# A change to a kernel

A Trainium2 kernel in Tile for eight cores. Each change is traced through the code before it is run; then its result is given, and at the end why.

## The inputs

From the reference program:

~~~python
D_MODEL = 1024
BATCH = 1
SEQ = 256
DEPTH = 2
GRID_W = 64
CTX_LEN = 256
N_MOD = 9
D_FF = 2816
GLA_HEADS = 4
GLA_DK = 64
GLA_DV = 128
GLA_GATE_RANK = 16
GLA_TAU = 16.0
GLA_CHUNK = 64
FOURIER_GROUPS = 4
FOURIER_CH = 128
MLA_HEADS = 8
MLA_NOPE = 64
MLA_ROPE = 32
MLA_V = 64
MLA_Q_RANK = 384
MLA_KV_RANK = 256
ROPE_BASE = 10000.0
Q_BLOCK = 128
N_BRANCH = 3
BRANCH_W = 512
EPS = 1e-6
IN_SPLIT = (
    ('gla_q', GLA_HEADS * GLA_DK),
    ('gla_k', GLA_HEADS * GLA_DK),
    ('gla_v', GLA_HEADS * GLA_DV),
    ('gla_g', GLA_HEADS * GLA_DV),
    ('gla_a_f', GLA_GATE_RANK),
    ('gla_a_b', GLA_GATE_RANK),
    ('fourier', FOURIER_GROUPS * FOURIER_CH),
    ('mla_cq', MLA_Q_RANK),
    ('mla_ckv', MLA_KV_RANK),
    ('mla_kr', MLA_ROPE),
    ('gates', N_BRANCH * D_MODEL),
)
D_IN = sum(s for _, s in IN_SPLIT)
kernel_name = 'hybrid_gla_fnet_mla_macaron'
_drawn_inputs = setup_float32
def setup_float32(seed: int = 0) -> dict:
    key = jax.random.key(0)
    ks = jax.random.split(key, 21)
    L, D = DEPTH, D_MODEL
    def nrm(k, shape, scale=1.0):
        return scale * jax.random.normal(k, shape, jnp.float32)
    return {
        'x': nrm(ks[0], (BATCH, SEQ, D)),
        'c': nrm(ks[1], (BATCH, D)),
        'ctx': nrm(ks[2], (BATCH, CTX_LEN, D)),
        'c_ctx': nrm(ks[3], (D,)),
        'w_mod': nrm(ks[4], (L, D, N_MOD * D), 0.5 * D ** -0.5),
        'b_mod': nrm(ks[5], (L, N_MOD * D), 0.01),
        'norm_pre': 1.0 + nrm(ks[6], (L, 3, D), 0.02),
        'norm_post': 1.0 + nrm(ks[7], (L, 3, D), 0.02),
        'ffn_w_gate': nrm(ks[8], (L, 2, D, D_FF), D ** -0.5),
        'ffn_w_up': nrm(ks[9], (L, 2, D, D_FF), D ** -0.5),
        'ffn_w_down': nrm(ks[10], (L, 2, D_FF, D), D_FF ** -0.5),
        'w_in': nrm(ks[11], (L, D, D_IN), D ** -0.5),
        'gla_w_decay': nrm(ks[12], (L, 2, GLA_GATE_RANK, GLA_HEADS * GLA_DK), GLA_GATE_RANK ** -0.5),
        'gla_b_decay': nrm(ks[13], (L, 2, GLA_HEADS * GLA_DK), 0.01),
        'gla_norm': 1.0 + nrm(ks[14], (L, GLA_DV), 0.02),
        'mla_q_norm': 1.0 + nrm(ks[15], (L, MLA_Q_RANK), 0.02),
        'mla_w_uq': nrm(ks[16], (L, MLA_Q_RANK, MLA_HEADS * (MLA_NOPE + MLA_ROPE)), MLA_Q_RANK ** -0.5),
        'mla_kv_norm': 1.0 + nrm(ks[17], (L, MLA_KV_RANK), 0.02),
        'mla_w_ukv': nrm(ks[18], (L, MLA_KV_RANK, MLA_HEADS * (MLA_NOPE + MLA_V)), MLA_KV_RANK ** -0.5),
        'w_branch': nrm(ks[19], (L, N_BRANCH, BRANCH_W, D), BRANCH_W ** -0.5),
        'w_out': nrm(ks[20], (L, D, D), D ** -0.5),
    }
def setup_float32(seed=0):
    import zlib
    import numpy as np
    out = dict(_drawn_inputs(seed))
    spreads = {}
    factors = {'b_mod': 2.719,
     'norm_pre': 3.586,
     'norm_post': 5.411,
     'gla_b_decay': 8.0,
     'gla_norm': 8.0,
     'mla_q_norm': 8.0,
     'mla_kv_norm': 8.0}
    for name, (base, spread) in spreads.items():
        noise = np.random.default_rng([zlib.crc32(name.encode()), seed]).standard_normal(out[name].shape)
        drawn = base * np.exp(spread * noise) if base else spread * noise
        out[name] = jnp.asarray(drawn.astype(out[name].dtype))
    for name, factor in factors.items():
        out[name] = (out[name] * factor).astype(out[name].dtype)
    return out
def setup_inputs():
    return {k: jnp.asarray(v).astype(jnp.bfloat16) for k, v in setup_float32(0).items()}
~~~

## The kernel

This version passes the check below. Parts that the changes do not touch are left out, as marked.

~~~python
import functools
import math
import numpy as np
import ml_dtypes
import concourse.bass as bass
from concourse import mybir
bf = mybir.dt.bfloat16
f32 = mybir.dt.float32
hf = mybir.dt.float16
AF = mybir.ActivationFunctionType
OP = mybir.AluOpType
AX = mybir.AxisListType
G8 = [list(range(8))]
EPS = 1e-6
CTX, LAT = 0, 1
def input_shard_spec():
    ax = ("core_a", "core_b", "hbm")
    return {
        "x": (None, ax, None),
        "ctx": (None, ax, None),
        "w_mod": (None, ax, None),
        "c": (None, ax),
# ... lines 23 to 31 left out
def _tables():
    cols = {}
    parts = []
    def add(name, a):
        a = np.asarray(a, np.float32)
        full = np.zeros((128, a.shape[1]), np.float32)
        full[: a.shape[0]] = a
        cols[name] = (sum(p.shape[1] for p in parts), a.shape[1])
        parts.append(full)
# ... lines 41 to 47 left out
    so, to = s % 64, t % 64
# ... lines 49 to 69 left out
    M = np.zeros((97, 128))
# ... lines 71 to 77 left out
    add("M", M)
    add("own0", np.concatenate([np.ones((32, 32)), np.zeros((32, 32)), np.ones((32, 32))]))
    ph = 2 * np.pi * np.outer(n, n) / 256
    for tt in range(2):
        add(f"Cn{tt}", np.cos(ph)[tt * 128:(tt + 1) * 128] / 16)
    for tt in range(2):
        add(f"Sn{tt}", -np.sin(ph)[tt * 128:(tt + 1) * 128] / 16)
    const = np.concatenate(parts, 1).astype(np.float16)
    own = np.concatenate([cosT, sinT, np.ones((32, 256))]).astype(np.float16)
    pc = 2 * np.pi * np.outer(i, i) / 128
    C, S = np.cos(pc) / math.sqrt(128), np.sin(pc) / math.sqrt(128)
    cc = np.concatenate([C[:, :64], S[:, :64], C[:, 64:], S[:, 64:]], 1).astype(np.float16)
    return cols, const, own, cc
RANK = {
    0: {"main": (0.0, 10.0), "gla": (0.0, 10.0), "mla": (0.0, 10.0), "side": (0.0, 10.0)},
    1: {"main": (1.0, 11.0), "gla": (1.0, 11.0), "mla": (1.0, 11.0), "side": (1.0, 11.0)},
}
AHEAD = 0.05
class Plan:
    def __init__(self):
        self.free = {}
        self.wrote = {}
        self.read = {}
        self.done = 0.0
    def cost(self, eng, op, out):
        n = 1
        for d in out.shape[1:]:
            n *= d
        if eng == "PE":
            return max(0.028, n * 0.00051) if op == "matmul" else 0.065
        return {"DVE": 0.035 + n * 0.00117, "ACT": 0.1 + n * 0.0008, "POOL": 0.06 + n * 0.0011}[eng]
    def note(self, eng, op, a, k):
        aps = [v for v in (*a, *k.values()) if hasattr(v, "tensor") and hasattr(v, "shape")]
        out, ins = aps[0], aps[1:]
        t = self.free.get(eng, 0.0)
        for v in ins:
            w, e = self.wrote.get(v.tensor.name, (0.0, eng))
            t = max(t, w + (0.12 if e != eng else 0.06 if eng != "PE" else 0.0))
        o = out.tensor.name
        w, e = self.wrote.get(o, (0.0, eng))
        t = max(t, w if e != eng else 0.0, self.read.get(o, (0.0, eng))[0] if self.read.get(o, (0.0, eng))[1] != eng else 0.0)
        end = t + self.cost(eng, op, out)
        self.free[eng] = end
        if end >= self.wrote.get(o, (0.0, eng))[0]:
            self.wrote[o] = (end, eng)
        for v in ins:
            if end >= self.read.get(v.tensor.name, (0.0, eng))[0]:
                self.read[v.tensor.name] = (end, eng)
        self.done = max(self.done, end)
    def engine(self, real, name):
        plan = self
        class Engine:
            def __getattr__(self, op):
                f = getattr(real, op)
                def call(*a, **k):
                    r = f(*a, **k)
                    plan.note(name, op, a, k)
                    return r
                return call
        return Engine()
def kernel(tc, ins, outs):
# ... lines 139 to 147 left out
    te, ve = plan.engine(nc.tensor, "PE"), plan.engine(nc.vector, "DVE")
    se, ge = plan.engine(nc.scalar, "ACT"), plan.engine(nc.gpsimd, "POOL")
# ... lines 150 to 155 left out
    with contextlib.ExitStack() as es:
# ... lines 157 to 162 left out
        def ps(dt=f32):
            t = pp.tile([128, 512] if dt == f32 else [128, 1024], dt, name="ps", tag="ps")
            ring.append(t[:].tensor.name)
            if len(ring) > 7:
                plan.read[ring[-1]] = (plan.read.get(ring[-8], (0.0, ""))[0] + 0.1, "")
            return t
        K = cp.tile([128, const_np.shape[1]], hf, name="K")
        def kt(name, r=128):
            a, w = cols[name]
            return K[0:r, a:a + w]
        epst = cp.tile([128, 4], f32, name="epst")
# ... lines 174 to 177 left out
        def sigmoid(t, clamp, src):
            ve.tensor_scalar(clamp, src, -40.0, None, OP.max)
            se.activation(clamp, clamp, AF.Exp, scale=-1.0)
            se.activation(clamp, clamp, AF.Ln, bias=1.0)
            se.activation(t, clamp, AF.Exp, scale=-1.0)
        twos = cp.tile([128, 128], bf, name="twos")
        threes = cp.tile([128, 128], bf, name="threes")
        ge.memset(twos[:], 2.0)
        ge.memset(threes[:], 3.0)
        idle = hp_.tile([128, 512], f32, name="idle")
        def keep_warm(t):
            for _ in range(int(t * 0.5 / 0.22)):
                nc.tensor.matmul(idle[:], lhsT=twos[:], rhs=twos[:].unsqueeze(1).to_broadcast([128, 4, 128]), start=True, stop=True)
        after = [None]
        def ld(out, in_):
            i = nc.sync.dma_start(out=out, in_=in_)
            plan.wrote[out.tensor.name] = (max(plan.free.get("DMA", 0.0), plan.free.get("PE", 0.0)) + 2.0, "DMA")
            if after[0] is not None:
                tc.add_manual_dep(i.ins, after[0].ins.name, mybir.DependencyInfo(mybir.DependencyClass.Sync, mybir.DependencyReason.DATA), reason="load pacing")
            return i
        def load_mod(l, j):
            t = wp.tile([128, 3072], bf, name="wm", tag="wm", bufs=2)
            for q2 in range(2):
                ld(t[:, q2 * 1536:(q2 + 1) * 1536], ins["w_mod"][l, :, j * 3072 + q2 * 1536:j * 3072 + (q2 + 1) * 1536])
                yield 1.15
            return t
        def load_gu(l, j):
            g = wp.tile([128, 8, 352], bf, name="wg", tag="wg", bufs=2)
            u = wp.tile([128, 8, 352], bf, name="wu", tag="wu", bufs=2)
            for nm, t in (("ffn_w_gate", g), ("ffn_w_up", u)):
                for q2 in range(2):
                    ld(t[:, 4 * q2:4 * q2 + 4], ins[nm][l, j, 512 * q2:512 * q2 + 512].rearrange("(k p) f -> p k f", p=128))
                    yield 1.08
            return g, u
        def load_d(l, j):
            d = wp.tile([128, 3, 1024], bf, name="wd", tag="wd", bufs=2)
            for i in range(3):
                m = min(128, 352 - 128 * i)
                ld(d[0:m, i], ins["ffn_w_down"][l, j, 128 * i:128 * i + m])
                yield 0.72
            return d
        def load_c(l):
            W = ins["w_in"][l].rearrange("(k p) f -> p k f", p=128)
            wc = wp.tile([128, 8, 736], bf, name="wc", tag="wc", bufs=1)
# ... lines 222 to 227 left out
            def rot():
                rot_o = wc[:, :, 672:704].rearrange("p k (a b c) -> p k a b c", a=2, b=2)
                rot_i = wc[:, :, 640:672].rearrange("p k (a b c) -> p k a b c", a=2, b=2)
                for b in range(2):
                    for a in range(2):
                        ge.tensor_copy(rot_o[:, :, a, b], rot_i[:, :, a, 1 - b])
            later.append(rot)
            return wc
        wdec = wp.tile([33, 2, 128], bf, name="wdec")
        wuq = wp.tile([128, 6, 128], bf, name="wuq")
        wukv = wp.tile([128, 4, 128], bf, name="wukv")
        ccK = cp.tile([128, 128], hf, name="ccK")
        town = cp.tile([96, 2, 32], hf, name="town")
        vec2 = cp.tile([14, 128], bf, name="vec2")
        def load_small():
            ge.memset(wdec[:], 0.0)
            ld(vec2[0:6], ins["mla_q_norm"].rearrange("l (a b) -> (l a) b", b=128))
            ld(vec2[6:10], ins["mla_kv_norm"].rearrange("l (a b) -> (l a) b", b=128))
            ld(vec2[10:12, 0:64], ins["gla_norm"][:, bass.ds(hp * 64, 64)])
            ld(vec2[10:12, 64:128], ins["gla_norm"][:, bass.ds(hq * 64, 64)])
            for dr in range(2):
                ld(wdec[16 * dr:16 * dr + 16, :, 64 * dr:64 * dr + 64], ins["gla_w_decay"][:, dr, :, bass.ds(hd * 64, 64)].rearrange("l r f -> r l f"))
                ld(wdec[32:33, :, 64 * dr:64 * dr + 64], ins["gla_b_decay"][:, dr:dr + 1, bass.ds(hd * 64, 64)].rearrange("l r f -> r l f"))
            ld(ccK[:], cc_d[:, bass.ds(hp * 128, 128)])
            ld(town[:, LAT], own_d[:, bass.ds(pid * 32, 32)])
        def small_ops():
            ge.tensor_copy(town[:, CTX], kt("own0", 96))
            ro = wuq[:, :, 96:128].rearrange("p k (a b c) -> p k a b c", a=2, b=2)
            ri = wuq[:, :, 64:96].rearrange("p k (a b c) -> p k a b c", a=2, b=2)
            for b in range(2):
                for a in range(2):
                    ge.tensor_copy(ro[:, :, a, b], ri[:, :, a, 1 - b])
            vectors2()
        def load_z(l):
            W = ins["w_in"][l].rearrange("(k p) f -> p k f", p=128)
            wz = wp.tile([128, 8, 960], bf, name="wz", tag="wz", bufs=1)
            def dup(a, b):
                later.append(lambda: ge.tensor_copy(wz[:, :, a:a + 64], wz[:, :, b:b + 64]))
# ... lines 266 to 287 left out
        def load_out(l):
            wbac = wp.tile([128, 8, 128], bf, name="wbac", tag="wbac", bufs=1)
            wbb = wp.tile([64, 8, 128], bf, name="wbb", tag="wbb", bufs=1)
# ... lines 291 to 296 left out
            wo = wp.tile([128, 1024], bf, name="wo", tag="wo", bufs=1)
# ... lines 298 to 300 left out
        def load_const(l):
            ld(wuq[:, :, 0:96], ins["mla_w_uq"].rearrange("l (k p) f -> p (l k) f", p=128))
            yield 0.82
            ld(wukv[:], ins["mla_w_ukv"].rearrange("l (k p) f -> p (l k) f", p=128))
            yield 0.73
            w = const_np.shape[1]
            for lo in range(nident, w, 1024):
                hi = min(w, lo + 1024)
                ld(K[:, lo:hi], const_d[:, lo:hi])
                yield (hi - lo) * 0.00072
            later.append(small_ops)
            return True
        L = {}
# ... lines 314 to 316 left out
        def used(key):
            uses[key] = uses.get(key, 0) + 1
        def enqueue(key, gen, dep=None):
            queue.append([key, gen, dep])
        def step(item):
            try:
                return next(item[1])
            except StopIteration as e:
                L[item[0]] = e.value
                if item[0][0] == "m":
                    later.extend([None, lambda: mod_one(*item[0][1:]), (lambda: coef_of(*item[0][1:], 0),)])
                queue.remove(item)
                return 0.0
        def finish_later():
            while later:
                f = later.pop(0)
                if f is not None:
                    (f[0] if isinstance(f, tuple) else f)()
        def pace(inst, t):
            after[0] = inst
            if later and not (isinstance(later[0], tuple) and arrival["m", "ma"] + 0.5 > plan.free["PE"]):
                f = later.pop(0)
                if f is not None:
                    (f[0] if isinstance(f, tuple) else f)()
            while t > 0.2:
                ok = [q for q in queue if q[2] is None or uses.get(q[2][0], 0) >= q[2][1]]
                if not ok:
                    return
                dt = step(ok[0])
                t -= dt
                plan.free["DMA"] = max(plan.free.get("DMA", 0.0), plan.free.get("PE", 0.0)) + dt
        def want(key):
            if key not in L:
                (item,) = [q for q in queue if q[0] == key]
                assert item[2] is None or uses.get(item[2][0], 0) >= item[2][1], key
                while key not in L:
                    step(item)
                finish_later()
            elif key[0] != "m":
                finish_later()
            return L[key]
        def load_now(g):
            while True:
                try:
                    next(g)
                except StopIteration as e:
                    return e.value
        cvec = cp.tile([128, 2], bf, name="cvec")
# ... lines 365 to 370 left out
        vnorm = cp.tile([96, 128], bf, name="vnorm")
        vbias = [cp.tile([72, 128], bf, name=f"vbias{l}") for l in range(2)]
# ... lines 373 to 375 left out
        xin = ap.tile([64, 1024], bf, name="xin", tag="ys", bufs=2)
# ... lines 377 to 382 left out
        identb = cp.tile([128, 128], bf, name="identb")
        ve.tensor_copy(identb[:], ident)
        sgc = cp.tile([128, 4], f32, name="sgc")
        sigmoid(sgc[:, 0:2], sgc[:, 2:4], cvec[:])
        silc = cp.tile([128, 2], hf, name="silc")
        ve.tensor_tensor(silc[:], sgc[:, 0:2], cvec[:], OP.mult)
        channel = {}
        def prepare(stream, token, **dsts):
            aps = [d[:] for d in dsts.values()]
            with tc.collective(replica_groups=G8, shared_outs=aps, sems=len(aps), stream=token) as cc:
                cc.wait_entry_barrier(synchronizes=aps)
            for (n, d), sem in zip(dsts.items(), cc.sems):
                channel[stream, n] = (cc, d, sem)
        arrival = {}
        def send(stream, n, src, dur=1.46, **pat):
            cc, d, sem = channel.pop((stream, n))
            inc = cc.remote_dma_broadcast_einops(d[:], src, remote_sem=sem, **pat)
            cc.wait_inc(sem, inc, acquire=[d[:]])
            t = max(plan.free.get("POOL", 0.0), plan.wrote[src.tensor.name][0] + 0.15)
            plan.free["POOL"] = t + 0.1
            plan.free["DMA"] = max(plan.free.get("DMA", 0.0), t + 0.4) + dur
            arrival[stream, n] = plan.free["DMA"] + 0.15
            plan.wrote[d[:].tensor.name] = (arrival[stream, n], "DMA")
            return d
        def until(*key):
            return (arrival[key],)
        vn = cp.tile([128, 96], f32, name="vn")
        vb = [cp.tile([128, 72], f32, name=f"vb{l}") for l in range(2)]
        def vectors(l):
            p2 = ps(bf)
            if l == 0:
                te.transpose(p2[:, 0:96], vnorm[:], identb[0:96, 0:96])
                ve.tensor_scalar(vn[:], p2[:, 0:96], 32.0, None, OP.mult)
            te.transpose(p2[:, 128:200], vbias[l][:], identb[0:72, 0:72])
            ve.tensor_copy(vb[l][:], p2[:, 128:200])
        def modulation(l, j, w):
            p = ps()
            for i in range(24):
                te.matmul(p[:, 2 * i:2 * i + 2], lhsT=w[:, i * 128:(i + 1) * 128], rhs=silc[:], start=True, stop=True)
            ms = ap.tile([128, 48], f32, name="ms", tag="ms", bufs=2)
            cpy = ve.tensor_copy(ms[:], p[:, 0:48])
            ma = ap.tile([128, 8, 48], f32, name="ma", tag="ma", bufs=1)
            prepare("m", "m", ma=ma)
            send("m", "ma", ms[:], 0.55, repeat="R p f -> S p R f")
            return ma, cpy
        def coefficients(l, j, ma):
            mb = cp.tile([128, 3, 8, 2], f32, name=f"mb{l}{j}")
# ... lines 430 to 433 left out
            A = cp.tile([128, 8, 2], f32, name=f"A{l}{j}")
            Gt = cp.tile([128, 8, 2], f32, name=f"G{l}{j}")
# ... lines 436 to 439 left out
            def bc(a):
                return a.unsqueeze(2).to_broadcast([128, 8, 32])
            return lambda s: (bc(A[:, :, s]), bc(mb[:, 0, :, s]), bc(Gt[:, :, s]))
        def rsq(srcs, d, n, m=128):
            p = ps()
            for i, a in enumerate(srcs):
                te.matmul(p[:, 0:n], lhsT=ones, rhs=a, start=(i == 0), stop=(i == len(srcs) - 1))
            r = ap.tile([128, n], f32, name=f"rs{n}", tag=f"rs{n}", bufs=2)
            se.activation(r[0:m], p[0:m, 0:n], AF.Ln, bias=epsb[d][0:m])
            se.activation(r[0:m], r[0:m], AF.Exp, scale=-0.5)
            return r
        def bk(r, k):
            return r[:].unsqueeze(1).to_broadcast([128, k, 32])
        X = []
        for s in range(2):
            X.append(cp.tile([128, 8, 32], f32, name=f"X{s}"))
# ... lines 456 to 458 left out
        pv = p[:, 0:512].rearrange("p (k s t) -> p s k t", k=8, s=2)
        for s in range(2):
            ve.tensor_copy(X[s][:], pv[:, s])
        def pre_norm(s, coef):
            A, B, _ = coef(s)
            sq = ap.tile([128, 8, 32], bf, name="sq", tag="sq", bufs=2)
            se.activation(sq[:], X[s][:], AF.Square)
            u = ap.tile([128, 8, 32], f32, name="u", tag="u", bufs=2)
            ve.tensor_tensor(u[:], X[s][:], A, OP.mult)
            yield 0, 0.5, False
            r = rsq([sq[:, k] for k in range(8)], 1024, 32)
            ve.tensor_tensor(u[:], u[:], bk(r, 8), OP.mult)
            h = ap.tile([128, 8, 32], hf, name="h", tag="h", bufs=2)
            ve.tensor_tensor(h[:], u[:], B, OP.add)
            return h
        def prep_h(s):
            prepare(s, f"h{s}", hA=ap.tile([128, 8, 8, 32], hf, name=f"hA{s}", tag=f"hA{s}", bufs=1))
        def prep_mix(s, out):
            d = dict(hA=ap.tile([128, 8, 8, 32], hf, name=f"hA{s}", tag=f"hA{s}", bufs=1),
                     cA=ap.tile([128, 8, 8, 32], hf, name=f"cA{s}", tag=f"cA{s}", bufs=1))
            if out:
                d["bA"] = ap.tile([64, 8, 256], hf, name="bA", tag="bA", bufs=2)
                d["acA"] = ap.tile([128, 8, 256], hf, name="acA", tag="acA", bufs=2)
            prepare(s, f"x{s}", **d)
        def prep_rv(s):
            prepare(s, f"r{s}", rv=ap.tile([128, 8, 8, 32], hf, name=f"rv{s}", tag=f"rv{s}", bufs=1))
        def gather_h(s, h):
            return send(s, "hA", h[:], repeat="R p k t -> S p R k t")
        def residual(s, coef, rv, scale_m, prep=None):
            _, _, Gc = coef(s)
            p = ps()
            for r in range(8):
                te.matmul(p[:, 0:256], lhsT=scale_m, rhs=rv[:, r].rearrange("p k t -> p (k t)"), start=(r == 0), stop=(r == 7))
            pv = p[:, 0:256].rearrange("p (k t) -> p k t", k=8)
            sq = ap.tile([128, 8, 32], bf, name="sq", tag="sq", bufs=2)
            se.activation(sq[:], pv, AF.Square)
            u = ap.tile([128, 8, 32], f32, name="u", tag="u", bufs=2)
            ve.tensor_tensor(u[:], pv, Gc, OP.mult)
            if prep is not None:
                prep()
            yield 0.9, 0.5, False
            r = rsq([sq[:, k] for k in range(8)], 1024, 32)
            ve.tensor_tensor(u[:], u[:], bk(r, 8), OP.mult)
            ve.tensor_tensor(X[s][:], X[s][:], u[:], OP.add)
        def scatter_y(s, lhs_list):
            ys = ap.tile([128, 8, 8, 32], hf, name="ys", tag="ys", bufs=2)
            def evacuate(p, d2):
                pv = p[:].rearrange("p (k s t) -> p k s t", k=2, s=8)
                ov = ys[:, :, 2 * d2:2 * d2 + 2, :].rearrange("p s k t -> p k s t")
                ve.tensor_copy(ov[:, 0], pv[:, 0])
                se.copy(ov[:, 1], pv[:, 1])
            prev = None
            for d2 in range(4):
                p = ps()
                for e in range(2):
                    mm = lhs_list(2 * d2 + e)
                    for i, (a, b) in enumerate(mm):
                        q = te.matmul(p[:, e * 256:(e + 1) * 256], lhsT=a, rhs=b, start=(i == 0), stop=(i == len(mm) - 1))
                        if e == 0 and i == 0 and d2 < 2 and len(mm) > 1:
                            pace(q, 0.65)
                if prev is not None:
                    prev()
                prev = functools.partial(evacuate, p, d2)
                yield 0.27 * len(mm), 0, True
            prev()
            return send(s, "rv", ys[:], rearrange="R p S k t -> S p R k t")
        def ffn(l, j, s, hA):
            wg, wu = want(("gu", l, j))
            acts = []
            def proj(ww, ft, m):
                o = ps()[0:m, 0:256]
                for k in range(8):
                    i = te.matmul(o, lhsT=ww[:, k, ft * 128:ft * 128 + m], rhs=hA[:, :, k, :], start=(k == 0), stop=(k == 7))
                    if k == 0:
                        pace(i, 0.85)
                return o
            ms = (128, 128, 96)
            sg = []
            prev = None
            def silu(ft, g):
                m = ms[ft]
                c = ap.tile([128, 256], f32, name="th", tag="th", bufs=2)
                t = ap.tile([128, 256], hf, name="sg", tag="sg", bufs=4)
                sigmoid(t[0:m], c[0:m], g)
                ve.scalar_tensor_tensor(t[0:m], t[0:m], 1.0 / 16, g, OP.mult, OP.mult)
                sg.append(t)
            def act(ft, u):
                m = ms[ft]
                a = ap.tile([128, 256], hf, name="act", tag="act", bufs=6)
                ve.tensor_tensor(a[0:m], sg[ft][0:m], u, OP.mult)
                acts.append((a, m))
            for ww, post in ((wg, silu), (wu, act)):
                if ww is wu:
                    prep_rv(s)
                for ft in range(3):
                    o = proj(ww, ft, ms[ft])
                    if prev is not None:
                        prev()
                    prev = functools.partial(post, ft, o)
                    yield 1.1, 0, True
            prev()
            yield 0, 0.4, True
            used(("gu", l, j))
            wd = want(("d", l, j))
            rv = yield from scatter_y(s, lambda dt: [(wd[0:m, i, dt * 128:(dt + 1) * 128], a[0:m]) for i, (a, m) in enumerate(acts)])
            used(("d", l, j))
            return rv
        def gather_c(l, s, h, wc):
            p = ps()
            for t in range(6):
                m = 128 if t < 5 else 96
                for k in range(8):
                    te.matmul(p[0:m, t * 32:t * 32 + 32], lhsT=wc[:, k, t * 128:t * 128 + m], rhs=h[:, k, :], start=(k == 0), stop=(k == 7))
            pv = p[:, 0:192].rearrange("p (t n) -> p t n", t=6)
            t5 = ap.tile([97, 32], hf, name="t5", tag="t5", bufs=2)
            ge.memset(t5[96:97, :], 1.0)
            ve.tensor_tensor(t5[0:96, :], pv[0:96, 5, :], town[:, s], OP.mult)
            sq = ap.tile([128, 5, 32], bf, name="sqc", tag="sqc", bufs=2)
            se.activation(sq[:], pv[:, 0:5], AF.Square)
            u = ap.tile([128, 5, 32], f32, name="uc", tag="uc", bufs=2)
            ve.tensor_tensor(u[:], pv[:, 0:5], nrmv[l][:, 0:5].unsqueeze(2).to_broadcast([128, 5, 32]), OP.mult)
            yield 1.4, 0.5, False
            p2 = ps()
            te.matmul(p2[:, 0:32], lhsT=kt("M", 97), rhs=t5[:], start=True, stop=True)
            pay = ap.tile([128, 8, 32], hf, name="pay", tag="pay", bufs=2)
            ge.memset(pay[:, 6:8, :], 0.0)
            ve.tensor_copy(pay[:, 5, :], p2[:, 0:32])
            pr = ps()
            for o, ww, lo, hi in ((0, twos, 0, 3), (32, threes, 3, 5)):
                for t in range(lo, hi):
                    te.matmul(pr[:, o:o + 32], lhsT=ww[:], rhs=sq[:, t], start=(t == lo), stop=(t == hi - 1))
            rc = ap.tile([128, 2, 32], f32, name="rc", tag="rc", bufs=2)
            se.activation(rc[:], pr[:, 0:64].rearrange("p (a b) -> p a b", a=2), AF.Ln, bias=epsb[768])
            se.activation(rc[:], rc[:], AF.Exp, scale=-0.5)
            for i, (lo, hi) in enumerate(((0, 3), (3, 5))):
                ve.tensor_tensor(pay[:, lo:hi], u[:, lo:hi], rc[:, i].unsqueeze(1).to_broadcast([128, hi - lo, 32]), OP.mult)
            return send(s, "cA", pay[:], repeat="R p k t -> S p R k t")
        def ztile(hA, wz, c, m=128, z_pace=0.85):
            p = ps()
            for k in range(8):
                i = te.matmul(p[0:m, 0:256], lhsT=wz[:, k, c:c + m], rhs=hA[:, :, k, :], start=(k == 0), stop=(k == 7))
                if k == 0 and z_pace:
                    pace(i, z_pace)
            return p
        nrmv = [cp.tile([128, 6], f32, name=f"nrmv{l}") for l in range(2)]
        def vectors2():
            p = ps(bf)
            te.transpose(p[:, 0:12], vec2[0:12], identb[0:12, 0:12])
            for l in range(2):
                t = nrmv[l]
                ve.tensor_scalar(t[:, 0:3], p[:, 3 * l:3 * l + 3], math.sqrt(768.0), None, OP.mult)
                ve.tensor_scalar(t[:, 3:5], p[:, 6 + 2 * l:8 + 2 * l], math.sqrt(768.0), None, OP.mult)
                ve.tensor_scalar(t[:, 5:6], p[:, 10 + l:11 + l], math.sqrt(128.0), None, OP.mult)
            vectors(1)
        def rope_keys(l, s, cA, wukv):
            kT = ap.tile([128, 256], hf, name=f"kT{s}", tag=f"kT{s}", bufs=1)
# ... lines 615 to 619 left out
            cK = ap.tile([128, 2, 256], hf, name="cK", tag="cK", bufs=1)
            ve.tensor_copy(cK[:].rearrange("p k (r t) -> p k r t", r=8), cA[:, :, 3:5, :].rearrange("p r k t -> p k r t"))
            vS = ap.tile([128, 2, 64], hf, name=f"vS{s}", tag=f"vS{s}", bufs=1)
# ... lines 623 to 628 left out
        def mla(l, s, cA, wuq, kvs, dst):
# ... lines 630 to 632 left out
            qT = ap.tile([128, 256], hf, name="qT", tag="qT", bufs=2)
# ... lines 634 to 637 left out
            pT = ap.tile([128, 4, 256], hf, name="pT", tag="pT", bufs=2)
            Ps = []
            mxs = []
            for qt in range(2):
# ... lines 642 to 644 left out
                mx = ap.tile([128, 4], f32, name="mx", tag="mx", bufs=4)
# ... lines 646 to 648 left out
            for p, mx in mxs:
                P = ap.tile([128, 512], hf, name="P", tag="P", bufs=4)
# ... lines 651 to 655 left out
            yield 0.13 * nk // 128, (1.5 if nk == 256 else 2.3), False
            for qt, P in enumerate(Ps):
                p = ps(hf)
                for t in range(nk // 128):
# ... lines 660 to 663 left out
            for t in range(nk // 128):
                te.matmul(p[64:128, 0:256], lhsT=kvs[t // 2][1][:, t % 2, :], rhs=pT[:, t, :], start=(t == 0), stop=(t == nk // 128 - 1))
            se.copy(dst[64:128, :], p[64:128, 0:256])
        def fourier(s, hA, wz):
            p = ztile(hA, wz, 448)
            xT = ap.tile([128, 256], hf, name="xT", tag="xT", bufs=2)
            se.copy(xT[:], p[:, 0:256])
            yield 1.1, 0.6, False
            p = ps()
            for tt in range(2):
                te.matmul(p[:, tt * 128:(tt + 1) * 128], lhsT=xT[:, tt * 128:(tt + 1) * 128], rhs=ccK[:], start=True, stop=True)
            a = ap.tile([128, 2, 128], hf, name="fa", tag="fa", bufs=2)
            se.copy(a[:], p[:, 0:256].rearrange("p (a b) -> p a b", a=2))
            yield 0.12, 0.6, False
            p = ps()
            i = 0
            for tt in range(2):
                for c, nm in ((0, "Cn"), (64, "Sn")):
                    te.matmul(p[0:64, 0:256], lhsT=a[:, tt, c:c + 64], rhs=kt(f"{nm}{tt}"), start=(i == 0), stop=(i == 3))
                    i += 1
            yb = ap.tile([64, 256], hf, name="yb", tag="yb", bufs=2)
            se.copy(yb[:], p[0:64, 0:256])
            return send(s, "bA", yb[:], 0.73, repeat="R p f -> S p R f")
        def gla_z(l, s, hA, wz, wc, want_out):
# ... lines 688 to 691 left out
            aT = ap.tile([33, 256], hf, name="aT", tag="aT", bufs=2)
# ... lines 693 to 695 left out
            kS = ap.tile([128, 256], hf, name="kS", tag="kS", bufs=2)
# ... lines 697 to 702 left out
            e = ap.tile([128, 256], f32, name="th", tag="th", bufs=2)
# ... lines 704 to 706 left out
            la = ap.tile([128, 2, 128], bf, name="la", tag="la", bufs=2)
# ... lines 708 to 711 left out
            if want_out:
                qS = ap.tile([128, 256], hf, name="qS", tag="qS", bufs=2)
# ... lines 714 to 716 left out
            vT = ap.tile([128, 256], hf, name="vT", tag="vT", bufs=2)
# ... lines 718 to 728 left out
            E = ap.tile([128, 256], f32, name="E", tag="E", bufs=1)
            ve.tensor_scalar(E[:], pE[:, 0:256], 40.0, -40.0, OP.min, OP.max)
            gg = ap.tile([128, 6], f32, name="gg", tag=f"gg{s}", bufs=1)
            se.activation(gg[:, 0:5], pE[:, 256:261], AF.Exp)
            en = ap.tile([128, 256], f32, name="en", tag="en", bufs=1)
            se.activation(en[:], E[:], AF.Exp, scale=-1.0)
            kk = ap.tile([128, 256], bf, name="kk", tag="kk", bufs=2)
            ve.tensor_tensor(kk[:], kS[:], en[:], OP.mult)
            qq = None
            if want_out:
                se.activation(E[:], E[:], AF.Exp)
                qq = ap.tile([128, 256], bf, name="qq", tag="qq", bufs=2)
# ... lines 741 to 749 left out
            v = ap.tile([128, 2, 128], hf, name="v", tag="v", bufs=2)
            ve.tensor_copy(v[:], pv[:, 0:256].rearrange("p (a b) -> p a b", a=2))
            if want_out:
                tg = ap.tile([64, 256], hf, name="tg", tag="tg", bufs=2)
                tq = ap.tile([128, 256], f32, name="th", tag="th", bufs=2)
# ... lines 755 to 758 left out
        def gla_state(s, gg, kk, qq, v, st, want_out):
# ... lines 760 to 762 left out
            kt_ = ap.tile([128, 2, 128], bf, name="ktok", tag="ktok", bufs=2)
            se.copy(kt_[:], pt[:, 0:256].rearrange("p (a b) -> p a b", a=2))
            at = []
            if want_out:
                for dr, nm in ((0, "maskF"), (1, "maskB")):
# ... lines 768 to 772 left out
                    a = ap.tile([128, 256], bf, name="att", tag="att", bufs=4)
# ... lines 774 to 781 left out
            U = ap.tile([128, 4, 128], f32, name="U", tag=f"U{s}", bufs=1)
            sb = ap.tile([128, 4, 128], bf, name="sb", tag="sb", bufs=2)
# ... lines 784 to 786 left out
            else:
                Uc, gc = st
                cr = ap.tile([128, 1], f32, name="cr", tag="cr", bufs=2)
# ... lines 790 to 802 left out
        def gla_out(l, s, v, qq, at, sb, tg, dst):
            po = ps()
            for tt in range(2):
                cs = slice(tt * 128, (tt + 1) * 128)
                te.matmul(po[:, cs], lhsT=v[:, tt, :], rhs=at[0][:, cs], start=True, stop=False)
                te.matmul(po[:, cs], lhsT=v[:, tt, :], rhs=at[1][:, cs], start=False, stop=False)
                for c in (2 * tt, 2 * tt + 1):
                    te.matmul(po[:, c * 64:c * 64 + 64], lhsT=sb[:, c, :], rhs=qq[:, c * 64:c * 64 + 64], start=False, stop=(c % 2 == 1))
            sq = ap.tile([128, 256], bf, name="sqo", tag="sqo", bufs=2)
            se.activation(sq[:], po[:, 0:256], AF.Square)
            to = ap.tile([64, 256], f32, name="to", tag="to", bufs=2)
            ve.scalar_tensor_tensor(to[:], po[0:64, 0:256], nrmv[l][0:64, 5:6], tg[:], OP.mult, OP.mult)
            yield 0.4, 0.5, False
            r = rsq([sq[:]], 128, 256, 64)
            ve.tensor_tensor(dst[0:64, :], to[:], r[0:64, :], OP.mult)
        def gates(hA, wz):
            r = []
            def sig(p):
                c = ap.tile([128, 256], f32, name="th", tag="th", bufs=2)
                tg = ap.tile([128, 256], hf, name="tgt", tag="tgt", bufs=6)
                sigmoid(tg[:], c[:], p[:, 0:256])
                r.append(tg)
            prev = None
            for b in (1, 0, 2):
                p = ztile(hA, wz, 576 + b * 128)
                if prev is not None:
                    sig(prev)
                prev = p
                yield 1.1, 0, True
            sig(prev)
            return r
        def merge(s, gts, acA, bA, wbac, wbb, wo):
            m = None
            for b, tg in zip((1, 0, 2), gts):
                pb = ps()
                for r in range(8):
                    if b == 0:
                        a, x = wbac[0:64, r, :], acA[0:64, r, :]
                    elif b == 1:
                        a, x = wbb[:, r, :], bA[:, r, :]
                    else:
                        a, x = wbac[64:128, r, :], acA[64:128, r, :]
                    te.matmul(pb[:, 0:256], lhsT=a, rhs=x, start=(r == 0), stop=(r == 7))
                t = ap.tile([128, 256], hf, name="mt", tag="mt", bufs=2)
                ve.tensor_tensor(t[:], tg[:], pb[:, 0:256], OP.mult)
                yield 1.1, (0.9 if b == 2 else 0), False
                if m is not None:
                    o = ap.tile([128, 256], hf, name=f"mo{b}", tag=f"mo{b}", bufs=1)
                    ve.tensor_tensor(o[:], m[:], t[:], OP.add)
                    m = o
                else:
                    m = t
            return (yield from scatter_y(s, lambda dt: [(wo[:, dt * 128:(dt + 1) * 128], m[:])]))
        coefs = {}
        shared = {}
        def start():
            vectors(0)
            ma, cpy = modulation(0, 0, L["m", 0, 0])
            after[0] = cpy
            L["gu", 0, 0] = load_now(gu_first)
            keep_warm(6.0)
            ld(vbias[1][:], ins["b_mod"][1].rearrange("(a b) -> a b", b=128))
            used(("m", 0, 0))
            coefs[0, 0] = coefficients(0, 0, ma)
        for key, fn, dep in (
            (("d", 0, 0), load_d, None), (("m", 0, 1), load_mod, None), (("const", 0), load_const, None), (("c", 0), load_c, None),
# ... lines 869 to 876 left out
        def need(key, where=None):
            where = shared if where is None else where
            while key not in where:
                yield None
        tasks = []
        def spawn(s, kind, gen):
            tasks.append([plan.free["PE"], False, RANK[s][kind], gen, False])
        def mla_task(l, s, cA, ac, box):
            yield 0, until(s, "cA"), False
            kvs = rope_keys(l, s, cA, wukv[:, 2 * l:2 * l + 2])
            shared["kv", l, s] = kvs
            yield 0.7, 0, False
            if ac is None:
                return
            prep_rv(s)
            kv = [kvs]
            if s == LAT:
                yield from need(("kv", l, CTX))
                kv.append(shared["kv", l, CTX])
            yield from mla(l, s, cA, wuq[:, 3 * l:3 * l + 3], kv, ac)
            yield 0.2 * len(kv), 0.4, False
            box["mla"] = True
        def gla_task(l, s, hN, cA, ac, box, out):
            yield 0, until(s, "hA"), True
            gg, kk, qq, v, tg = yield from gla_z(l, s, hN, L["z", l], L["c", l], out)
            st = None
            if s == LAT:
                yield from need(("st", l))
                st = shared["st", l]
            st, at, sb = yield from gla_state(s, gg, kk, qq, v, st, out)
            if s == CTX:
                shared["st", l] = st
            if out:
                yield from gla_out(l, s, v, qq, at, sb, tg, ac)
                yield 0.1, 0.9, False
                box["gla"] = True
        def side_task(l, s, hN, box):
            yield 0, until(s, "hA"), True
            wz = want(("z", l))
            bA = yield from fourier(s, hN, wz)
            yield 0.4, 0, True
            gts = yield from gates(hN, wz)
            used(("z", l))
            box["side"] = gts, bA
        mas = {}
        def mod_one(l, j):
            w = want(("m", l, j))
            if (l, j) not in mas:
                mas[l, j], _ = modulation(l, j, w)
                used(("m", l, j))
        def coef_of(l, j, s):
            mod_one(l, j)
            if (l, j) not in coefs:
                coefs[l, j] = coefficients(l, j, mas[l, j])
            return coefs[l, j]
        def prep_out():
            shared["xall"] = wp.tile([32, 8, 1024], bf, name="xall", tag="wz", bufs=1)
            prepare(LAT, "m", xall=shared["xall"])
        def stream(s):
            prep_h(s)
            h = yield from pre_norm(s, coefs[0, 0])
            hA = gather_h(s, h)
            yield 0.2, 0, True
            yield 0, until(s, "hA"), True
            for l in range(2):
                last = l == 1
                rv = yield from ffn(l, 0, s, hA)
                yield 0, until(s, "rv"), False
                c1 = coef_of(l, 1, s)
                yield from residual(s, coefs[l, 0], rv, eight, lambda: prep_mix(s, s == LAT or not last))
                yield 0.22, 1.7, False
                h = yield from pre_norm(s, c1)
                hN = gather_h(s, h)
                yield 0.22, 1.5, False
                want(("const", 0))
                cA = yield from gather_c(l, s, h, want(("c", l)))
                out = (s == LAT) or not last
                if ("z", l) not in L:
                    want(("z", l))
                ac = ap.tile([128, 256], hf, name="ac", tag="ac", bufs=2) if out else None
                box = {}
                spawn(s, "mla", mla_task(l, s, cA, ac, box))
                spawn(s, "gla", gla_task(l, s, hN, cA, ac, box, out))
                if not out:
                    return
                spawn(s, "side", side_task(l, s, hN, box))
                yield from need("gla", box)
                yield from need("mla", box)
                acA = send(s, "acA", ac[:], repeat="R p f -> S p R f")
                yield from need("side", box)
                gts, bA = box["side"]
                c2 = coef_of(l, 2, s)
                wout = want(("out", l))
                yield 0, until(s, "acA"), False
                rv = yield from merge(s, gts, acA, bA, *wout)
                used(("out", l))
                yield 0, until(s, "rv"), False
                yield from residual(s, coefs[l, 1], rv, ident, lambda: prep_h(s))
                yield 0.22, 1.7, False
                h = yield from pre_norm(s, c2)
                hA = gather_h(s, h)
                yield 0.22, 0, True
                yield 0, until(s, "hA"), True
                rv = yield from ffn(l, 1, s, hA)
                yield 0, until(s, "rv"), False
                if not last:
                    c0 = coef_of(1, 0, s)
                yield from residual(s, coefs[l, 2], rv, eight, prep_out if last else lambda: prep_h(s))
                if not last:
                    yield 0.22, 1.7, False
                    h = yield from pre_norm(s, c0)
                    hA = gather_h(s, h)
                    yield 0.22, 0, True
                    yield 0, until(s, "hA"), True
# ... lines 991 to 1022 left out
        xo = cp.tile([128, 8, 32], bf, name="xo")
# ... lines 1024 to 1027 left out
        xt = cp.tile([32, 1024], bf, name="xt")
# ... lines 1029 to 1034 left out
~~~

## The check

Each version is built for the chip and then run in the instruction-level simulator with its race detector on. The run must end, and the outputs must be finite and agree with the reference within bounds. A version can fail by a data race, a semaphore race, a deadlock, NaN or inf, wrong values, a read of memory that it has not written, or a refusal by the build. The simulator fills memory that was never written with NaN and refuses most reads of bytes that still belong to an earlier tile. Tile gives a tile its slot at its first write; tiles of one tag take their slots in the order in which the code first writes them, while other ready work may be reordered; a deadlock over slots is found when the kernel is built.

## Change 1, to the kernel above

~~~diff
--- before.py
+++ after.py
@@ -89,10 +89,10 @@
     cc = np.concatenate([C[:, :64], S[:, :64], C[:, 64:], S[:, 64:]], 1).astype(np.float16)
     return cols, const, own, cc
 RANK = {
-    0: {"main": (0.0, 10.0), "gla": (0.0, 10.0), "mla": (0.0, 10.0), "side": (0.0, 10.0)},
-    1: {"main": (1.0, 11.0), "gla": (1.0, 11.0), "mla": (1.0, 11.0), "side": (1.0, 11.0)},
+    0: {"main": (0.0, 10.0), "gla": (5.4, 11.2), "mla": (3.1, 19.1), "side": (11.7, 10.0)},
+    1: {"main": (4.3, 11.0), "gla": (1.0, 11.0), "mla": (1.7, 11.0), "side": (16.1, 11.0)},
 }
-AHEAD = 0.05
+AHEAD = 0.3
 class Plan:
     def __init__(self):
         self.free = {}
@@ -115,6 +115,8 @@
             t = max(t, w + (0.12 if e != eng else 0.06 if eng != "PE" else 0.0))
         o = out.tensor.name
         w, e = self.wrote.get(o, (0.0, eng))
+        if {e, eng} == {"DVE", "POOL"}:
+            w = 0.0
         t = max(t, w if e != eng else 0.0, self.read.get(o, (0.0, eng))[0] if self.read.get(o, (0.0, eng))[1] != eng else 0.0)
         end = t + self.cost(eng, op, out)
         self.free[eng] = end
@@ -459,27 +461,44 @@
         pv = p[:, 0:512].rearrange("p (k s t) -> p s k t", k=8, s=2)
         for s in range(2):
             ve.tensor_copy(X[s][:], pv[:, s])
+        halves = ((ve, slice(0, 4)), (ge, slice(4, 8)))
         def pre_norm(s, coef):
             A, B, _ = coef(s)
             sq = ap.tile([128, 8, 32], bf, name="sq", tag="sq", bufs=2)
             se.activation(sq[:], X[s][:], AF.Square)
             u = ap.tile([128, 8, 32], f32, name="u", tag="u", bufs=2)
-            ve.tensor_tensor(u[:], X[s][:], A, OP.mult)
+            for eng, k in halves:
+                eng.tensor_tensor(u[:, k], X[s][:, k], A[:, k], OP.mult)
             yield 0, 0.5, False
             r = rsq([sq[:, k] for k in range(8)], 1024, 32)
-            ve.tensor_tensor(u[:], u[:], bk(r, 8), OP.mult)
             h = ap.tile([128, 8, 32], hf, name="h", tag="h", bufs=2)
-            ve.tensor_tensor(h[:], u[:], B, OP.add)
+            for eng, k in halves:
+                eng.tensor_tensor(u[:, k], u[:, k], bk(r, 4), OP.mult)
+                eng.tensor_tensor(h[:, k], u[:, k], B[:, k], OP.add)
             return h
+        def first_norm(s):
+            sq = ap.tile([128, 8, 32], bf, name="sq", tag="sq", bufs=2)
+            se.activation(sq[:], X[s][:], AF.Square)
+            r = rsq([sq[:, k] for k in range(8)], 1024, 32)
+            u = ap.tile([128, 8, 32], f32, name="u", tag="u", bufs=2)
+            ve.tensor_tensor(u[:], X[s][:], bk(r, 8), OP.mult)
+            def finish(coef):
+                A, B, _ = coef(s)
+                h = ap.tile([128, 8, 32], hf, name="h", tag="h", bufs=2)
+                ve.tensor_tensor(u[:], u[:], A, OP.mult)
+                ve.tensor_tensor(h[:], u[:], B, OP.add)
+                return h
+            return finish
         def prep_h(s):
             prepare(s, f"h{s}", hA=ap.tile([128, 8, 8, 32], hf, name=f"hA{s}", tag=f"hA{s}", bufs=1))
         def prep_mix(s, out):
             d = dict(hA=ap.tile([128, 8, 8, 32], hf, name=f"hA{s}", tag=f"hA{s}", bufs=1),
                      cA=ap.tile([128, 8, 8, 32], hf, name=f"cA{s}", tag=f"cA{s}", bufs=1))
-            if out:
-                d["bA"] = ap.tile([64, 8, 256], hf, name="bA", tag="bA", bufs=2)
-                d["acA"] = ap.tile([128, 8, 256], hf, name="acA", tag="acA", bufs=2)
             prepare(s, f"x{s}", **d)
+        def prep_b(s):
+            prepare(s, f"b{s}", bA=ap.tile([64, 8, 256], hf, name="bA", tag="bA", bufs=2))
+        def prep_ac(s):
+            prepare(s, f"b{s}", acA=ap.tile([128, 8, 256], hf, name="acA", tag="acA", bufs=2))
         def prep_rv(s):
             prepare(s, f"r{s}", rv=ap.tile([128, 8, 8, 32], hf, name=f"rv{s}", tag=f"rv{s}", bufs=1))
         def gather_h(s, h):
@@ -498,29 +517,43 @@
                 prep()
             yield 0.9, 0.5, False
             r = rsq([sq[:, k] for k in range(8)], 1024, 32)
-            ve.tensor_tensor(u[:], u[:], bk(r, 8), OP.mult)
-            ve.tensor_tensor(X[s][:], X[s][:], u[:], OP.add)
-        def scatter_y(s, lhs_list):
+            for eng, k in halves:
+                eng.tensor_tensor(u[:, k], u[:, k], bk(r, 4), OP.mult)
+                eng.tensor_tensor(X[s][:, k], X[s][:, k], u[:, k], OP.add)
+        def scatter_y(s, lhs_list, n, before=lambda: None):
             ys = ap.tile([128, 8, 8, 32], hf, name="ys", tag="ys", bufs=2)
             def evacuate(p, d2):
                 pv = p[:].rearrange("p (k s t) -> p k s t", k=2, s=8)
                 ov = ys[:, :, 2 * d2:2 * d2 + 2, :].rearrange("p s k t -> p k s t")
                 ve.tensor_copy(ov[:, 0], pv[:, 0])
                 se.copy(ov[:, 1], pv[:, 1])
-            prev = None
-            for d2 in range(4):
+            def product(p, d2, e, lo, hi):
+                mm = lhs_list(2 * d2 + e)
+                for i in range(lo, min(hi, len(mm))):
+                    q = te.matmul(p[:, e * 256:(e + 1) * 256], lhsT=mm[i][0], rhs=mm[i][1], start=(i == 0), stop=(i == n - 1))
+                    if e == 0 and i == 0 and d2 < 2 and n > 1:
+                        pace(q, 0.65)
+            p = [ps(), ps()]
+            for lo, hi in ((0, 2), (2, 3)):
+                for d2 in range(2):
+                    product(p[d2], d2, 0, lo, hi)
+                if lo == 0:
+                    before()
+            for d2 in range(2):
+                product(p[d2], d2, 1, 0, 3)
+            prev = functools.partial(evacuate, p[0], 0), functools.partial(evacuate, p[1], 1)
+            if n > 1:
+                yield 1, 0, True
+            for d2 in range(2, 4):
                 p = ps()
                 for e in range(2):
-                    mm = lhs_list(2 * d2 + e)
-                    for i, (a, b) in enumerate(mm):
-                        q = te.matmul(p[:, e * 256:(e + 1) * 256], lhsT=a, rhs=b, start=(i == 0), stop=(i == len(mm) - 1))
-                        if e == 0 and i == 0 and d2 < 2 and len(mm) > 1:
-                            pace(q, 0.65)
-                if prev is not None:
-                    prev()
-                prev = functools.partial(evacuate, p, d2)
-                yield 0.27 * len(mm), 0, True
-            prev()
+                    product(p, d2, e, 0, 3)
+                for f in prev:
+                    f()
+                prev = [functools.partial(evacuate, p, d2)]
+                if n > 1:
+                    yield 1, 0, True
+            prev[0]()
             return send(s, "rv", ys[:], rearrange="R p S k t -> S p R k t")
         def ffn(l, j, s, hA):
             wg, wu = want(("gu", l, j))
@@ -556,11 +589,9 @@
                         prev()
                     prev = functools.partial(post, ft, o)
                     yield 1.1, 0, True
-            prev()
-            yield 0, 0.4, True
             used(("gu", l, j))
             wd = want(("d", l, j))
-            rv = yield from scatter_y(s, lambda dt: [(wd[0:m, i, dt * 128:(dt + 1) * 128], a[0:m]) for i, (a, m) in enumerate(acts)])
+            rv = yield from scatter_y(s, lambda dt: [(wd[0:m, i, dt * 128:(dt + 1) * 128], a[0:m]) for i, (a, m) in enumerate(acts)], 3, prev)
             used(("d", l, j))
             return rv
         def gather_c(l, s, h, wc):
@@ -665,6 +696,7 @@
                 te.matmul(p[64:128, 0:256], lhsT=kvs[t // 2][1][:, t % 2, :], rhs=pT[:, t, :], start=(t == 0), stop=(t == nk // 128 - 1))
             se.copy(dst[64:128, :], p[64:128, 0:256])
         def fourier(s, hA, wz):
+            prep_b(s)
             p = ztile(hA, wz, 448)
             xT = ap.tile([128, 256], hf, name="xT", tag="xT", bufs=2)
             se.copy(xT[:], p[:, 0:256])
@@ -833,6 +865,7 @@
             return r
         def merge(s, gts, acA, bA, wbac, wbb, wo):
             m = None
+            prep_rv(s)
             for b, tg in zip((1, 0, 2), gts):
                 pb = ps()
                 for r in range(8):
@@ -852,7 +885,7 @@
                     m = o
                 else:
                     m = t
-            return (yield from scatter_y(s, lambda dt: [(wo[:, dt * 128:(dt + 1) * 128], m[:])]))
+            return (yield from scatter_y(s, lambda dt: [(wo[:, dt * 128:(dt + 1) * 128], m[:])], 1))
         coefs = {}
         shared = {}
         def start():
@@ -860,6 +893,9 @@
             ma, cpy = modulation(0, 0, L["m", 0, 0])
             after[0] = cpy
             L["gu", 0, 0] = load_now(gu_first)
+            for s in range(2):
+                prep_h(s)
+                firsts.append(first_norm(s))
             keep_warm(6.0)
             ld(vbias[1][:], ins["b_mod"][1].rearrange("(a b) -> a b", b=128))
             used(("m", 0, 0))
@@ -888,7 +924,6 @@
             yield 0.7, 0, False
             if ac is None:
                 return
-            prep_rv(s)
             kv = [kvs]
             if s == LAT:
                 yield from need(("kv", l, CTX))
@@ -907,6 +942,7 @@
             if s == CTX:
                 shared["st", l] = st
             if out:
+                prep_ac(s)
                 yield from gla_out(l, s, v, qq, at, sb, tg, ac)
                 yield 0.1, 0.9, False
                 box["gla"] = True
@@ -919,6 +955,7 @@
             used(("z", l))
             box["side"] = gts, bA
         mas = {}
+        firsts = []
         def mod_one(l, j):
             w = want(("m", l, j))
             if (l, j) not in mas:
@@ -933,9 +970,7 @@
             shared["xall"] = wp.tile([32, 8, 1024], bf, name="xall", tag="wz", bufs=1)
             prepare(LAT, "m", xall=shared["xall"])
         def stream(s):
-            prep_h(s)
-            h = yield from pre_norm(s, coefs[0, 0])
-            hA = gather_h(s, h)
+            hA = gather_h(s, firsts[s](coefs[0, 0]))
             yield 0.2, 0, True
             yield 0, until(s, "hA"), True
             for l in range(2):
~~~

### Trace

1. The diff, hunk by hunk.
- `RANK`, `AHEAD`: constants of the emission order.
- `Plan.note`: the estimated write-after-write time between DVE and POOL becomes 0.
- `halves`, `pre_norm`, `residual`: the SBUF elementwise work on `u`, `h` and `X[s]` splits into k 0–3 on `ve` and 4–7 on `ge`.
- `first_norm`: tags `sq`, `u`, `rs32`, `h`, and one PSUM tile through `rsq`.
- `prep_mix` loses `bA` and `acA`. `prep_b` and `prep_ac` take them over under token `b{s}`.
- `scatter_y`: two PSUM tiles open at once, a split e=0 group, a `before` hook, `n`.
- `ffn`: the last `prev()` becomes `before`.
- `fourier`, `merge`, `mla_task`, `gla_task`: `prep_b`, `prep_rv` and `prep_ac` are placed or moved.
- `start`, `stream`: `prep_h` and the first normalisation move into `start`; list `firsts` is new.

2. `note` and the constants. Does `w = 0.0` remove a real wait? `call` runs `r = f(*a, **k)` first and only then `plan.note(...)`. Plan holds floats that steer emission, while the dependencies come from the operands of the issued instruction. No semaphore goes away. The loop that uses `RANK` and `AHEAD` is left out, so the exact interleaving is not known and steps 6 and 7 must allow for any.

3. `halves`. Operands of `ge`: `u` f32 SBUF, `X[s]` f32 SBUF, `A[:, k]` a slice of `bc(A[:, :, s])`, so [128,4,32] over an SBUF tile. `bk(r, 4)` is [128,4,32] from `rs32`, which `rsq` writes through ScalarE into SBUF. The Trainium skill says GpSimd cannot touch PSUM at all, so the PSUM operand matters: in `residual`, `ve.tensor_tensor(u[:], pv, Gc, OP.mult)` stays whole on `ve`. Nothing in PSUM reaches `ge`.
Data flow: k 4–7 of `u` in `residual` is written by DVE and then read by POOL, a traced dependency on one tile. `X` halves are disjoint, 0–3 and 4–7, together all 8. `sq` reads all of `X` afterwards on ACT, and `send` reads all of `h`; both have two producers under traced tiles. Could a POOL instruction read stale bytes from the POOL instruction before it? The second reads `u[:, 4:8]` that the first wrote, on the same partitions, hence on the same Q7 core. The cross-core hazard that the Trainium skill describes is a read of partitions that a different core wrote, and Tile orders this pair in any case, through the traced dependency on `u`.

4. `scatter_y` from `ffn`, n = 3. At entry the up loop has run `act` for ft 0 and 1; `prev` is `act` for ft 2. `acts` has 2 entries.
First trip, (0,2): d2=0, e=0: `range(0, min(2, 2))` gives i=0 with start and i=1, into bank p[0] columns 0–255. The same follows for d2=1 in p[1]. Then `before()` appends the third act. Trip (2,3): `lhs_list` is evaluated anew, length 3, so i=2 with stop = (2 == 2). Then e=1 in p[0]: i=0..2 with start.
Does the start of e=1 destroy e=0? A start clears the written bits of the whole 2 KiB bank but no data. The e=0 group of that bank finished at i=2, earlier in PE order, and PE writes land in issue order. The interleaved e=0 groups sit in two different tiles, hence different banks. No partial sum is overwritten.
Last trips: d2=2 and d2=3 run `product(p, d2, e, 0, 3)`, complete groups one after another. `prev` is first a tuple of two partials, evacuated in the d2=2 trip; then a list of one, evacuated in d2=3; then `prev[0]()`. `ys` columns 0–7 are all written before `send`. The loop variable `p` is rebound from list to tile, but the partials already hold p[0] and p[1].

5. `scatter_y` from `merge`, n = 1. `mm` has 1 entry: (0,2) gives i=0 with start and stop; (2,3) gives `range(2, 1)`, empty; e=1 gives i=0. No yield executes, yet the function contains yields, so `yield from` still receives the return value. `m` is final at the call.

6. PSUM slots. The ring arithmetic (`ring[-8]`) points to 7 slots; the pool line itself is left out. Open across a yield: an `ffn` stream now holds p[0] and p[1], with a third tile briefly; `gates` holds one; the printed parts of `residual`, `gla_out`, `gather_c` and `fourier` read theirs before yielding. Can `pace` strand a tile? `pace(q, 0.65)` may emit a `modulation` while p[0] and the up tile of ft 2 are open. That tile is copied out at once, and p[1] takes its slot only at its own first write. Two streams give 2+2 plus a transient, or 2 plus the side tasks. What `gla_z` and `mla` hold is left out. No sum shown reaches 7.

7. Pool tags. `u` has 2 slots. In `start`, `first_norm(0)` and `first_norm(1)` hold both until `finish`. Who asks for a third? `residual(0)` does, but after `firsts[0](...)` has read the first `u` for the last time; that slot frees. `stream(1)` needs its own `finish` before its next `u`. `h` is taken only in `finish`; `sq` and `rs32` are used up immediately. If both streams sit in `ffn`, `sg` with 4 slots can block a `silu`. The `act` that frees it writes another tag, but whether it is emitted ahead rests on the loop that is left out; the gate tiles held meanwhile fit the ring.

8. Early use of names. `first_norm` reads `X`, filled by `ve.tensor_copy(X[s][:], pv[:, s])` earlier in the text. `firsts` is defined below `start`, beside `mas`. The call of `start` is left out, so whether it follows that line is not shown. `finish` computes X·r·A+B, the same product in another order.

9. Channels. `hA`: the `prep_h(s)` in `start` feeds the first `gather_h`; the later `prep_h` and `prep_mix` calls each pair with one send. `rv`: `ffn` prepares and sends, `residual` consumes, then `merge` prepares after that in the same stream, so the single slot `rv{s}` is free. The last CTX layer returns before `merge`, and `mla_task` no longer prepares; no channel is left over.
`bA`: `prep_b(s)` opens `fourier`, before its send. `acA`: `prep_ac(s)` precedes `gla_out`, and `need("gla", box)` precedes the send. Two slots each; the third user is LAT l=1, emitted after LAT's own l=0 `merge` read its pair.

10. Token `b{s}`. Can `prep_ac` open while `bA` is prepared but not sent? Yes: `fourier` yields twice between `prep_b` and `send`, and the gla task may advance there. Each `prepare` takes its own `cc` and `cc.sems`, stored under separate keys `(s, "bA")` and `(s, "acA")`, and `wait_inc(sem, inc, acquire=[d[:]])` waits on its own. All cores emit one program, so the barriers meet in one order. In the printed code other tokens did not have two prepared collectives with the first unsent. The Trainium skill does not say whether a stream allows that; no printed line shows a shared semaphore.

11. Weighing. The split accumulation, `acts` growth, POOL operands and slot lifetimes hold. The riskiest new access is the pair of outstanding collectives on `b{s}`; the separate `cc.sems` per `prepare` answer it as far as the lines show. The remaining risk is a slot cycle under the new ranks or that token. The forecast is a pass, with a deadlock the likeliest alternative.

Verdict before the run: it passes the check (chance of passing: 77 in 100).

### Result

The version failed with a semaphore race.

~~~text
concourse.bass_interp.WorkerRaceCondition: Worker process crashed during simulation: 1 (exit code 1), 2 (exit code 1), 3 (exit code 1), 4 (exit code 1), 5 (exit code 1), 6 (exit code 1), 7 (exit code 1), 8 (exit code 1)
Worker 1 raised bass_rust.SemaphoreRace: core 4 (I-1420) increments semaphore 247:monotonic_247 from 18 to 20 and is ordered neither after Pool (I-1306)'s wait for it >= 16 nor after core 6 (I-1304) (incremented it to 2), core 7 (I-1304) (incremented it to 4), core 0 (I-1304) (incremented it to 6), core 5 (I-1304) (incremented it to 8), core 3 (I-1304) (incremented it to 10), core 2 (I-1304) (incremented it to 12), core 1 (I-1304) (incremented it to 14), core 4 (I-1304) (incremented it to 16), which that wait counted: on hardware it may land first and be what that wait saw instead.
(The other workers' errors are in this exception's `raised`, and on stderr.)
~~~

## Trying a fix

Step 10 weighed this pair but saw no shared semaphore. Eight I-1304 increments of 2 reach 16, which Pool (I-1306) waits for; `wait_inc` executes nothing, so this is likely the entry barrier of token `b{s}`. Core 4's I-1420, from 18 to 20, is then the next barrier's signal on that token: `prep_ac` after `prep_b`. `acA` is another tile, so with `bA` not yet sent nothing makes that signal wait for `bA` from every core, which would prove their waits passed. Moving both out of `prep_mix`, whose single-slot `hA` gave that order, set it off. A repair needs one token per buffer, and each repeat ordered after the previous exchange. Tags `bA` and `acA` let LAT's second prepare take CTX's slot; per-stream tags with one slot order it after LAT's own reads.

~~~diff
--- before.py
+++ after.py
@@ -497,7 +497,7 @@
             prepare(s, f"x{s}", **d)
         def prep_b(s):
-            prepare(s, f"b{s}", bA=ap.tile([64, 8, 256], hf, name="bA", tag="bA", bufs=2))
+            prepare(s, f"b{s}", bA=ap.tile([64, 8, 256], hf, name=f"bA{s}", tag=f"bA{s}", bufs=1))
         def prep_ac(s):
-            prepare(s, f"b{s}", acA=ap.tile([128, 8, 256], hf, name="acA", tag="acA", bufs=2))
+            prepare(s, f"a{s}", acA=ap.tile([128, 8, 256], hf, name=f"acA{s}", tag=f"acA{s}", bufs=1))
         def prep_rv(s):
             prepare(s, f"r{s}", rv=ap.tile([128, 8, 8, 32], hf, name=f"rv{s}", tag=f"rv{s}", bufs=1))
~~~

`prep_ac` no longer signals on the token of `prep_b`. LAT's second prepare of either buffer waits for its own layer-0 `merge` reads, hence for data each core sent after its barrier wait. Two slots of each size remain in all, so space is unchanged, and `merge` precedes the reuse, so no slot cycle appears. Two more tokens need two more semaphores, likely available. Another fault hidden behind the first, in left-out code, is the larger risk. Chance of passing: 81 in 100.

The patched version passed the check.

The run confirms that the two edits together clear the race; it was not a run on a chip. The separate token takes the second barrier's signal off the semaphore of the first. "A repair needs one token per buffer" is too strong: one `prepare` for both, as in `prep_mix`, shares one barrier. Nor did `hA` give "that order" within a layer: no second barrier existed there. Two more tokens are the price.

## Why change 1 failed

The rule comes from the message: an increment must be ordered after an earlier wait on the same semaphore, or at least after the increments that this wait counted.

Before the change one `prepare` under `x{s}` covered `hA`, `cA`, `bA` and `acA`: one barrier per layer, so no second signal could follow within it. The single slot of `hA{s}` tied the next layer's barrier to reads of data that every core had sent.

After the change, with `bA` prepared but not yet sent, nothing orders the second signal. `bA` and `acA` are first read in `merge`, after both `prep_b` and `prep_ac`, whichever came first.

On a chip likely only the checker objects (not run), although the message warns of hardware: if I-1420 follows core 4's own I-1306, all eight I-1304 were already issued, so a wait met early still finds every buffer offered.

The trace in hindsight. Step 10 reached the place and closed it wrongly. It rested on "Each `prepare` takes its own `cc` and `cc.sems`" and on "no printed line shows a shared semaphore". `cc.sems` serve the data of `send`. The entry barrier is a separate call, `cc.wait_entry_barrier(synchronizes=aps)`, inside a collective opened with `stream=token`, and step 10 never asked where its count lives. "the barriers meet in one order" took equal program order on all cores for an order between one core's second signal and another core's first wait.

The step had looked at the very case, a `bA` that is prepared but not sent. Listing what the code reads between `prep_b` and `prep_ac` would have shown no arrival on `b{s}` there.

Step 11 repeated that "the separate `cc.sems` per `prepare` answer it", which is false for the barrier's count, and ranked a deadlock as the likeliest alternative, though it had named the right pair. The patched version keeps the split accumulation, the POOL halves and the moved prepares, and it passed: steps 3, 4 and 5 hold.

To carry over. When one prepared collective is split into two under the same stream token, check that each core's signal for the second entry barrier is ordered after every receiver's wait at the first, or after the signals which that wait counted. Reading data that every core sent through the first, before the second signal, gives such an order. Separate receive semaphores say nothing about the barrier's own count.
